# Start-up loads split into early and late parts, with part of the layer-0 modulation weights streamed through the shared slot ring

A Trainium2 kernel in Tile, reviewed for correctness before it was run.

## The reference

~~~python
import jax, jax.numpy as jnp
from jax import lax
import numpy as np
D_MODEL = 2048
BATCH = 1
SEQ = 256
DEPTH = 2
N_MIXERS = 2
N_RWKV = (DEPTH + 1) // 2
N_CONV = DEPTH // 2
HEAD_SIZE = 64
N_HEADS = D_MODEL // HEAD_SIZE
DECAY_LORA = 96
AAA_LORA = 96
VALUE_LORA = 64
GATE_LORA = 256
CONV_WIDTH = 31
FFN_CONV_WIDTH = 3
D_FF = ((8 * D_MODEL // 3 + 127) // 128) * 128
RMS_EPS = 1e-6
LN_EPS = 1e-5
GN_EPS = 64e-5
kernel_name = "rwkv7_conformer_conv_interleaved_adaln"
def rms_norm(z, g, eps=RMS_EPS):
    zf = z.astype(jnp.float32)
    y = zf * lax.rsqrt(jnp.mean(zf * zf, axis=-1, keepdims=True) + eps)
    return (y * g.astype(jnp.float32)).astype(z.dtype)
def layer_norm(z, g, b, eps=LN_EPS):
    zf = z.astype(jnp.float32)
    mu = jnp.mean(zf, axis=-1, keepdims=True)
    var = jnp.mean(jnp.square(zf - mu), axis=-1, keepdims=True)
    y = (zf - mu) * lax.rsqrt(var + eps)
    return (y * g.astype(jnp.float32) + b.astype(jnp.float32)).astype(z.dtype)
def modulate(h, shift, scale):
    return h * (1 + scale[:, None, :]) + shift[:, None, :]
def token_shift(z):
    return jnp.pad(z, ((0, 0), (1, 0), (0, 0)))[:, :-1]
def causal_depthwise_conv(z, w, b):
    K = w.shape[0]
    y = lax.conv_general_dilated(
        z, w[:, None, :].astype(z.dtype), window_strides=(1,),
        padding=((K - 1, 0),), dimension_numbers=("NWC", "WIO", "NWC"),
        feature_group_count=z.shape[-1])
    return y + b
def wkv7_scan(r, decay, k, v, a, b):
    Bsz, T, H, N = r.shape
    def step(S, inp):
        r_t, w_t, k_t, v_t, a_t, b_t = inp
        sa = jnp.einsum('bhij,bhj->bhi', S, a_t)
        S = (S * w_t[:, :, None, :] + sa[..., None] * b_t[:, :, None, :]
             + v_t[..., None] * k_t[:, :, None, :])
        y = jnp.einsum('bhij,bhj->bhi', S, r_t)
        return S, y
    seq_major = lambda z: jnp.moveaxis(z, 1, 0)
    S0 = jnp.zeros((Bsz, H, N, N), jnp.float32)
    _, ys = lax.scan(step, S0, tuple(seq_major(z) for z in (r, decay, k, v, a, b)))
    return jnp.moveaxis(ys, 0, 1)
def rwkv7_time_mix(h, mu, w_rkv, w0, w1, w2, a0, a1, a2, g1, g2, k_k, k_a, r_k,
                   lnx_g, lnx_b, w_o, v_first=None, v0=None, v1=None, v2=None):
    Bsz, T, C = h.shape
    f32 = jnp.float32
    xx = token_shift(h) - h
    x_rkv = h[None] + xx[None] * mu[:3, None, None, :]
    r, k, v = jnp.einsum('nbtc,ncd->nbtd', x_rkv, w_rkv)
    xv = x_rkv[2]
    xw, xa, xg = (h + xx * mu[n] for n in (3, 4, 5))
    log_w = -jax.nn.softplus(-(w0 + jnp.tanh(xw @ w1) @ w2)) - 0.5
    a = jax.nn.sigmoid(a0 + (xa @ a1) @ a2)
    g = jax.nn.sigmoid(xg @ g1) @ g2
    if v_first is not None:
        v = v + (v_first - v) * jax.nn.sigmoid(v0 + (xv @ v1) @ v2)
    heads = lambda z: z.reshape(Bsz, T, N_HEADS, HEAD_SIZE)
    kk = heads(k * k_k).astype(f32)
    kk = kk / jnp.maximum(jnp.linalg.norm(kk, axis=-1, keepdims=True), 1e-12)
    k = k * (1 + (a - 1) * k_a)
    rh, kh, vh, ah = heads(r), heads(k), heads(v), heads(a)
    decay = jnp.exp(-jnp.exp(heads(log_w).astype(f32)))
    y = wkv7_scan(rh.astype(f32), decay, kh.astype(f32), vh.astype(f32),
                  -kk, kk * ah.astype(f32))
    mean = jnp.mean(y, axis=-1, keepdims=True)
    var = jnp.mean(jnp.square(y - mean), axis=-1, keepdims=True)
    y = ((y - mean) * lax.rsqrt(var + GN_EPS)).reshape(Bsz, T, C)
    y = (y * lnx_g.astype(f32) + lnx_b.astype(f32)).astype(h.dtype)
    bonus = (jnp.sum(rh * kh * r_k, axis=-1, keepdims=True) * vh).reshape(Bsz, T, C)
    return ((y + bonus) * g) @ w_o, v
def conformer_conv_module(h, w_pw1, b_pw1, w_dw, b_dw, ln_g, ln_b, w_pw2, b_pw2):
    u = jax.nn.glu(h @ w_pw1 + b_pw1, axis=-1)
    u = causal_depthwise_conv(u, w_dw, b_dw)
    u = jax.nn.silu(layer_norm(u, ln_g, ln_b))
    return u @ w_pw2 + b_pw2
def conv_glu_ffn(h, w_up, w_dw, b_dw, w_down):
    gate, val = jnp.split(h @ w_up, 2, axis=-1)
    gate = causal_depthwise_conv(gate, w_dw, b_dw)
    return (jax.nn.silu(gate) * val) @ w_down
def setup_inputs(seed: int = 0) -> dict:
    key = jax.random.key(seed)
    ks = iter(jax.random.split(key, 64))
    C, F, H, N = D_MODEL, D_FF, N_HEADS, HEAD_SIZE
    def nrm(shape, std):
        return std * jax.random.normal(next(ks), shape, jnp.float32)
    def unif(shape, lo, hi):
        return jax.random.uniform(next(ks), shape, jnp.float32, lo, hi)
    return {
        "x": nrm((BATCH, SEQ, C), 1.0),
        "c": nrm((BATCH, C), 1.0),
        "ada_w": nrm((DEPTH, C, 6 * C), 0.5 * C ** -0.5),
        "ada_b": nrm((DEPTH, 6 * C), 0.01),
        "norm_mix_g": 1.0 + nrm((DEPTH, C), 0.02),
        "norm_ffn_g": 1.0 + nrm((DEPTH, C), 0.02),
        "rwkv_mu": unif((N_RWKV, 6, C), 0.0, 1.0),
        "rwkv_w_rkv": nrm((N_RWKV, 3, C, C), C ** -0.5),
        "rwkv_w0": unif((N_RWKV, C), -6.0, -1.0),
        "rwkv_w1": nrm((N_RWKV, C, DECAY_LORA), C ** -0.5),
        "rwkv_w2": nrm((N_RWKV, DECAY_LORA, C), 0.5 * DECAY_LORA ** -0.5),
        "rwkv_a0": nrm((N_RWKV, C), 0.5),
        "rwkv_a1": nrm((N_RWKV, C, AAA_LORA), C ** -0.5),
        "rwkv_a2": nrm((N_RWKV, AAA_LORA, C), 0.5 * AAA_LORA ** -0.5),
        "rwkv_v0": nrm((N_RWKV - 1, C), 0.5),
        "rwkv_v1": nrm((N_RWKV - 1, C, VALUE_LORA), C ** -0.5),
        "rwkv_v2": nrm((N_RWKV - 1, VALUE_LORA, C), 0.5 * VALUE_LORA ** -0.5),
        "rwkv_g1": nrm((N_RWKV, C, GATE_LORA), C ** -0.5),
        "rwkv_g2": nrm((N_RWKV, GATE_LORA, C), GATE_LORA ** -0.5),
        "rwkv_k_k": 0.85 + nrm((N_RWKV, C), 0.05),
        "rwkv_k_a": 1.0 + nrm((N_RWKV, C), 0.05),
        "rwkv_r_k": nrm((N_RWKV, H, N), 0.1),
        "rwkv_lnx_g": 1.0 + nrm((N_RWKV, C), 0.02),
        "rwkv_lnx_b": nrm((N_RWKV, C), 0.01),
        "rwkv_w_o": nrm((N_RWKV, C, C), C ** -0.5),
        "conv_w_pw1": nrm((N_CONV, C, 2 * C), C ** -0.5),
        "conv_b_pw1": nrm((N_CONV, 2 * C), 0.01),
        "conv_w_dw": nrm((N_CONV, CONV_WIDTH, C), CONV_WIDTH ** -0.5),
        "conv_b_dw": nrm((N_CONV, C), 0.01),
        "conv_ln_g": 1.0 + nrm((N_CONV, C), 0.02),
        "conv_ln_b": nrm((N_CONV, C), 0.01),
        "conv_w_pw2": nrm((N_CONV, C, C), C ** -0.5),
        "conv_b_pw2": nrm((N_CONV, C), 0.01),
        "ffn_w_up": nrm((DEPTH, C, 2 * F), C ** -0.5),
        "ffn_w_dw": nrm((DEPTH, FFN_CONV_WIDTH, F), FFN_CONV_WIDTH ** -0.5),
        "ffn_b_dw": nrm((DEPTH, F), 0.01),
        "ffn_w_down": nrm((DEPTH, F, C), F ** -0.5),
        "final_norm_g": 1.0 + nrm((C,), 0.02),
    }
def reference(x, c, ada_w, ada_b, norm_mix_g, norm_ffn_g,
              rwkv_mu, rwkv_w_rkv, rwkv_w0, rwkv_w1, rwkv_w2, rwkv_a0, rwkv_a1, rwkv_a2,
              rwkv_v0, rwkv_v1, rwkv_v2, rwkv_g1, rwkv_g2, rwkv_k_k, rwkv_k_a, rwkv_r_k,
              rwkv_lnx_g, rwkv_lnx_b, rwkv_w_o,
              conv_w_pw1, conv_b_pw1, conv_w_dw, conv_b_dw, conv_ln_g, conv_ln_b,
              conv_w_pw2, conv_b_pw2,
              ffn_w_up, ffn_w_dw, ffn_b_dw, ffn_w_down, final_norm_g):
    c_act = jax.nn.silu(c)
    v_first = None
    for i in range(DEPTH):
        mod = c_act @ ada_w[i] + ada_b[i]
        sh_m, sc_m, g_m, sh_f, sc_f, g_f = jnp.split(mod, 6, axis=-1)
        h = modulate(rms_norm(x, norm_mix_g[i]), sh_m, sc_m)
        j = i // N_MIXERS
        if i % N_MIXERS == 0:
            if v_first is None:
                out, v_first = rwkv7_time_mix(
                    h, rwkv_mu[j], rwkv_w_rkv[j], rwkv_w0[j], rwkv_w1[j], rwkv_w2[j],
                    rwkv_a0[j], rwkv_a1[j], rwkv_a2[j], rwkv_g1[j], rwkv_g2[j],
                    rwkv_k_k[j], rwkv_k_a[j], rwkv_r_k[j], rwkv_lnx_g[j], rwkv_lnx_b[j],
                    rwkv_w_o[j])
            else:
                out, _ = rwkv7_time_mix(
                    h, rwkv_mu[j], rwkv_w_rkv[j], rwkv_w0[j], rwkv_w1[j], rwkv_w2[j],
                    rwkv_a0[j], rwkv_a1[j], rwkv_a2[j], rwkv_g1[j], rwkv_g2[j],
                    rwkv_k_k[j], rwkv_k_a[j], rwkv_r_k[j], rwkv_lnx_g[j], rwkv_lnx_b[j],
                    rwkv_w_o[j], v_first, rwkv_v0[j - 1], rwkv_v1[j - 1], rwkv_v2[j - 1])
        else:
            out = conformer_conv_module(
                h, conv_w_pw1[j], conv_b_pw1[j], conv_w_dw[j], conv_b_dw[j],
                conv_ln_g[j], conv_ln_b[j], conv_w_pw2[j], conv_b_pw2[j])
        x = x + g_m[:, None, :] * out
        h = modulate(rms_norm(x, norm_ffn_g[i]), sh_f, sc_f)
        x = x + g_f[:, None, :] * conv_glu_ffn(h, ffn_w_up[i], ffn_w_dw[i], ffn_b_dw[i], ffn_w_down[i])
    return rms_norm(x, final_norm_g)
_first_inputs = setup_inputs
def setup_inputs(seed=0):
    import zlib
    import numpy as np
    out = dict(_first_inputs(seed))
    spreads = {}
    factors = {'ada_b': 3.672,
     'norm_mix_g': 7.644,
     'norm_ffn_g': 51.44,
     'rwkv_w1': 62.414,
     'rwkv_w2': 52.894,
     'rwkv_k_k': 200.0,
     'rwkv_k_a': 4.039,
     'rwkv_lnx_g': 200.0,
     'rwkv_lnx_b': 200.0,
     'conv_b_pw1': 200.0,
     'conv_b_dw': 200.0,
     'conv_ln_g': 200.0,
     'conv_ln_b': 200.0,
     'conv_b_pw2': 200.0,
     'ffn_b_dw': 200.0,
     'final_norm_g': 23.378,
     'rwkv_w0': 7.48,
     'conv_w_pw1': 2.888,
     'conv_w_dw': 2.922}
    for name, (base, spread) in spreads.items():
        noise = np.random.default_rng([zlib.crc32(name.encode()), seed]).standard_normal(out[name].shape)
        drawn = base * np.exp(spread * noise) if base else spread * noise
        out[name] = __import__('jax').numpy.asarray(drawn.astype(out[name].dtype))
    for name, factor in factors.items():
        out[name] = (out[name] * factor).astype(out[name].dtype)
    return out
_narrow_inputs = setup_inputs
def setup_inputs(seed=0):
    out = dict(_narrow_inputs(seed))
    wider = {'rwkv_k_k': 3.41,
     'rwkv_lnx_g': 3.94,
     'rwkv_lnx_b': 8.01,
     'conv_b_pw1': 5.01,
     'conv_b_dw': 12.0,
     'conv_ln_g': 12.0,
     'conv_ln_b': 12.0,
     'conv_b_pw2': 12.0,
     'final_norm_g': 3.18}
    for name, times in wider.items():
        mean = out[name].mean()
        out[name] = (mean + times * (out[name] - mean)).astype(out[name].dtype)
    return out
_drawn_inputs = setup_inputs
def setup_inputs(seed=0):
    import zlib
    import numpy as np
    out = dict(_drawn_inputs(seed))
    spreads = {}
    factors = {'conv_ln_g': 2.749, 'conv_ln_b': 5.62, 'conv_b_pw2': 3.851}
    for name, (base, spread) in spreads.items():
        noise = np.random.default_rng([zlib.crc32(name.encode()), seed]).standard_normal(out[name].shape)
        drawn = base * np.exp(spread * noise) if base else spread * noise
        out[name] = __import__('jax').numpy.asarray(drawn.astype(out[name].dtype))
    for name, factor in factors.items():
        out[name] = (out[name] * factor).astype(out[name].dtype)
    return out
~~~

## The kernel before

This version passed the check below.

Parts that the change does not touch are left out, as marked.

~~~python
import heapq
import math
from contextlib import ExitStack
import numpy as np
import concourse.bass as bass
import concourse.tile as tile
from concourse import mybir
from concourse._compat import with_exitstack
F32 = mybir.dt.float32
F32R = mybir.dt.float32r
AF = mybir.ActivationFunctionType
ALU = mybir.AluOpType
PSUM = bass.MemoryType.PSUM
DRAM = bass.MemoryType.DRAM
P = 128
T = 256
C = 2048
KT = C // P
F = 5504
FT = F // P
PARTS = ((0, 15), (15, 29), (29, FT))
SLOT = 260
L = 64
NC_ = T // L
DL = 96
RMS_EPS = 1e-6
LN_EPS = 1e-5
GN_EPS = 64e-5
NS = 44
NT = 26
V0 = 8
RP = 1
PL = 10
PUP = 1.05
PDN = 0.8
VL = 3
RS = (1, 1)
RG1 = 0
VPOOL = 1
SQI = 1
NF = 4
PD = 13
PU = 1.4
BG_K = 1
BG_G = 2
BGT = 10.0
VS = 0.42
V1 = 0.0
VP = 1.0
KM = 10
TPE = (1,)*14+(3,6)
TPO = (2,)*14+(4,5)
LOV = 3
LST = 512
NW = 3
ML = 6
UPP = (0, 0, 0, 0)
DNP = (0, 0, 0, 1)
BGN = 16
BGT2 = 7
WACT = 1
TQ = 2
NWO = 5
WO0 = 11.8
WOP = 6.5
GP = 8
RKP = 1
NG = 12
FP = (1,4,6)
NAQ = 4
AST = 17
AQI = 0
BXL = 5
XP = 99
TME = {mybir.EngineType.PE, mybir.EngineType.DVE, mybir.EngineType.Activation, mybir.EngineType.Pool}
NZ = 2
SLAG = 2
BX = 2
CME = {mybir.EngineType.PE}
KAPPA = math.exp(-0.5)
_PCOLS = [
    ("gam_mix", 2 * KT), ("gam_ffn", 2 * KT), ("gam_fin", KT),
    ("ada_b", 2 * 6 * KT), ("c", KT), ("mu", 6 * KT),
    ("w0", KT), ("a0", KT), ("k_k", KT), ("k_a", KT), ("r_k", KT),
    ("lnx_g", KT), ("lnx_b", KT),
    ("b_pw1", 2 * KT), ("w_cdw", 31 * KT), ("b_cdw", KT), ("cln_g", KT), ("cln_b", KT), ("b_pw2", KT),
    ("w_fdw", 2 * 3 * FT), ("b_fdw", 2 * FT),
]
POFF = {}
_o = 0
for _n, _w in _PCOLS:
    POFF[_n] = _o
    _o += _w
NPC = _o
_CCOLS = [("ident", P), ("bones", P), ("cen", P), ("ones", P), ("bo32", 32), ("sel", P),
          ("strict", T), ("incl", 2 * L), ("smask", T), ("eps", 4), ("e4", 1)]
COFF = {}
_o = 0
for _n, _w in _CCOLS:
    COFF[_n] = (_o, _w)
    _o += _w
NCC = _o
@with_exitstack
def trunk_kernel(ctx: ExitStack, tc: tile.TileContext, a, out):
    nc = tc.nc
    cp = ctx.enter_context(tc.tile_pool(name="cp", bufs=1))
    pool = ctx.enter_context(tc.tile_pool(name="pool", bufs=1))
    pp = ctx.enter_context(tc.tile_pool(name="pp", bufs=1, space=PSUM))
    dp = ctx.enter_context(tc.tile_pool(name="dp", bufs=1, space=DRAM))
    cnt = [0]
    AQ = (nc.sync, nc.gpsimd, nc.scalar)[AQI]
    SQ = (nc.sync, nc.gpsimd, nc.scalar)[SQI]
    def nm(s):
        cnt[0] += 1
        return f"{s}_{cnt[0]}"
    def slot(dt=F32):
        if dt == F32R:
            return pool.tile([P, 2, SLOT], F32R, tag="s2", bufs=NS, name=nm("s"))
        return pool.tile([P, 2, SLOT], F32, tag="s2", bufs=NS, name=nm("s"))
    def slot512():
        return slot().rearrange("p a t -> p (a t)")[:, :2 * T]
    def t1():
        return pool.tile([P, T], F32, tag="t1", bufs=NT, name=nm("t"))
    def raw_tile():
        return pool.tile([P, 2048], F32, tag="raw", bufs=4, name=nm("raw"))
    PB = {"mm": 1, "g": 3, "c": 2, "y": 2}
    cyc = [0]
    def ps(tag=None):
        if tag is None:
            tag = ("mm", "g", "c", "g", "y", "g", "c", "y")[cyc[0] % 8]
            cyc[0] += 1
        return pp.tile([P, 512], F32, tag=tag, bufs=PB[tag], name=nm("ps"))
    def vadd(o, x, y):
        nc.vector.tensor_tensor(out=o, in0=x, in1=y, op=ALU.add)
    def vsub(o, x, y):
        nc.vector.tensor_tensor(out=o, in0=x, in1=y, op=ALU.subtract)
    def vmul(o, x, y):
        nc.vector.tensor_tensor(out=o, in0=x, in1=y, op=ALU.mult)
    def stt(o, x, s, y, op0=ALU.mult, op1=ALU.add):
        nc.vector.scalar_tensor_tensor(out=o, in0=x, scalar=s, in1=y, op0=op0, op1=op1)
    def act(o, i, func=AF.Identity, bias=0.0, scale=1.0):
        nc.scalar.activation(out=o, in_=i, func=func, bias=bias, scale=scale)
    cst = cp.tile([P, NCC], F32, name="cst")
    par = cp.tile([P, NPC], F32, name="par")
    cb = cp.tile([P, C], F32, name="cb")
    nc.sync.dma_start(out=cb, in_=a["cb"])
    nc.sync.dma_start(out=par, in_=a["par"])
    def K(n):
        o, w = COFF[n]
        return cst[:, o:o + w]
    def pc(n, i=0, w=1):
        return par[:, POFF[n] + i:POFF[n] + i + w]
    ident, bones, cen, ones, bo32, sel = (K(n) for n in ("ident", "bones", "cen", "ones", "bo32", "sel"))
    strict = K("strict").rearrange("p (c t) -> p c t", c=NC_)
    incl = K("incl").rearrange("p (c t) -> p c t", c=2)
    eps_rms, eps_ln, eps_gn = (K("eps")[:, i:i + 1] for i in range(3))
    act(cb, cb, AF.Silu)
    md = [cp.tile([P, 6 * KT], F32, name=f"md{i}") for i in range(2)]
    geff = [cp.tile([P, 2 * KT], F32, name=f"geff{i}") for i in range(2)]
    omu = cp.tile([P, 6 * KT], F32, name="omu")
    nkk_c = cp.tile([P, KT], F32, name="nkk_c")
    oka = cp.tile([P, KT], F32, name="oka")
    plc = cp.tile([P, KT, NC_], F32, name="plc")
    def mod(l, piece, f):
        return md[l][:, piece * KT + f:piece * KT + f + 1]
    def ada_load(l, piece, f):
        r = [slot512() for _ in range(4)]
        for q in range(4):
            AQ.dma_start(out=r[q], in_=a["ada"][l, piece, f][:, q * 512:(q + 1) * 512])
        return r
    def ada(l, piece, f, r=None):
        parts = 4 if r else TQ if l == 0 and piece != 5 else 2
        w = C // parts
        if r is None:
            r = raw_tile()
            nc.sync.dma_start(out=r, in_=a["ada"][l, piece, f])
            r = [r[:, q * w:(q + 1) * w] for q in range(parts)]
        for q in range(parts):
            nc.vector.tensor_tensor_reduce(
                out=r[q], in0=r[q], in1=cb[:, q * w:(q + 1) * w], scale=1.0,
                scalar=mod(l, piece, f) if q else pc("ada_b", (l * 6 + piece) * KT + f),
                op0=ALU.mult, op1=ALU.add, accum_out=mod(l, piece, f))
        if piece in (1, 4):
            g = "gam_mix" if piece == 1 else "gam_ffn"
            j = 0 if piece == 1 else KT
            stt(geff[l][:, j + f:j + f + 1], mod(l, piece, f), 1.0, pc(g, l * KT + f), ALU.add, ALU.mult)
    jobs = []
    def bg(n):
        for _ in range(min(n, len(jobs))):
            ada(*jobs.pop(0))
    def split_w(r, k0, k1, step=1024, eng=None):
        w = (k1 - k0) * P
        hi = pool.tile([P, 1024], F32R, tag="hi", bufs=3, name=nm("hi"))
        v = r[:, k0 * P:k1 * P]
        lo = pool.tile([P, 1024], F32R, tag="lo", bufs=3, name=nm("lo"))
        for o in range(0, w, step):
            s = slice(o, min(w, o + step))
            nc.scalar.copy(hi[:, s], v[:, s])
            (eng or nc.vector).tensor_tensor(out=lo[:, s], in0=v[:, s], in1=hi[:, s], op=ALU.subtract)
        return hi, lo
    def mm_pair(acc, hi, lo, j, x, first, last, n=T):
        c = slice(j * P, (j + 1) * P)
# ... lines 203 to 205 left out
    def load_w(src):
        w = src.shape[-1]
        r = raw_tile()
        nc.sync.dma_start(out=r[:, :w], in_=src)
        return r
    def linears(srcs, ops, tag=None, cols=T, eng=None, raws=None, step=1024):
# ... lines 212 to 215 left out
        for k0 in range(0, n, 8):
            k1 = min(n, k0 + 8)
            e = eng[k0 // 8] if isinstance(eng, tuple) else eng
            sp = [split_w(r, k0, k1, step if e is None else LST, e) for r in raws]
            for k in range(k0, k1):
                for acc, (hi, lo) in zip(accs, sp):
# ... lines 222 to 225 left out
    class k_outer:
        def __init__(self, srcs, eng=None):
            self.eng = eng or nc.vector
            self.raws = [load_w(x) for x in srcs]
            self.accs = [ps() for _ in srcs]
# ... lines 231 to 233 left out
        def more(self):
            k0 = 2 * len(self.sp)
            if k0 >= KT:
                return
            hi = pool.tile([P, 1024], F32R, tag="hi", bufs=3, name=nm("hi"))
            lo = pool.tile([P, 1024], F32R, tag="lo", bufs=3, name=nm("lo"))
            for j, r in enumerate(self.raws):
                d, v = slice(2 * j * P, 2 * (j + 1) * P), r[:, k0 * P:(k0 + 2) * P]
                nc.scalar.copy(hi[:, d], v)
                self.eng.tensor_tensor(out=lo[:, d], in0=v, in1=hi[:, d], op=ALU.subtract)
            self.sp.append((hi, lo))
        def feed(self, o):
            k = self.n
            self.n += 1
            hi, lo = self.sp[k // 2]
            for w, q in ((hi, 0), (lo, 0), (hi, 1)):
                for j, acc in enumerate(self.accs):
                    c = slice((2 * j + k % 2) * P, (2 * j + k % 2 + 1) * P)
                    nc.tensor.matmul(acc[:, :T], lhsT=w[:, c], rhs=o[:, q, :T], start=k == 0 and w is hi and q == 0, stop=k == KT - 1 and q == 1)
    def linear_native(r, hs32, tag=None):
        acc = ps(tag)
        n = len(hs32)
        for k in range(n):
            nc.tensor.matmul(acc[:, :T], lhsT=r[:, k * P:(k + 1) * P], rhs=hs32[k], start=k == 0, stop=k == n - 1)
        return acc
    def split_x(src, o):
        nc.scalar.copy(o[:, 0, :T], src)
        vsub(o[:, 1, :T], src, o[:, 0, :T])
    def sq_acc(st, x):
        s = t1()
        act(s, x, AF.Square)
        if st[0] is None:
            st[0] = s
        else:
            vadd(st[0], st[0], s)
    def rstd_of(st):
        p = ps("g")
        nc.tensor.matmul(p[:, :T], lhsT=ones, rhs=st[0], start=True, stop=True)
        s = t1()
        act(s, p[:, :T], AF.Sqrt, bias=eps_rms, scale=1.0 / C)
        r = t1()
        nc.vector.reciprocal(r, s)
        return r
    hs = [slot() for _ in range(KT // 2)]
    def hv(f):
        return hs[f // 2][:, f % 2, :T]
    for i in range(KT // 2):
        nc.sync.dma_start(out=hs[i][:, :, :T], in_=a["xT"][:, 2 * i:2 * i + 2, :])
    nc.sync.dma_start(out=cst, in_=a["cst"])
    st = [None]
    for f in range(KT):
        sq_acc(st, hv(f))
    rstd = rstd_of(st)
    nc.vector.tensor_scalar(out=omu, in0=pc("mu", 0, 6 * KT), scalar1=-1.0, scalar2=1.0, op0=ALU.mult, op1=ALU.add)
    nc.vector.tensor_scalar(out=nkk_c, in0=pc("k_k", 0, KT), scalar1=-1.0, scalar2=None, op0=ALU.mult)
    nc.vector.tensor_scalar(out=oka, in0=pc("k_a", 0, KT), scalar1=-1.0, scalar2=1.0, op0=ALU.mult, op1=ALU.add)
    def xmix(n, f, t):
        act(t, hv(f), scale=omu[:, n * KT + f:n * KT + f + 1])
        stt(t[:, 1:T], hv(f)[:, 0:T - 1], pc("mu", n * KT + f), t[:, 1:T])
    tw = cp.tile([P, T], F32, name="tw")
    ta = cp.tile([P, T], F32, name="ta")
    tg = cp.tile([P, 2, T], F32, name="tg")
    cc = slot512().rearrange("p (k m) -> p k m", k=KT)
    nc.gpsimd.memset(cc, 0.0)
    act(cc[:, :, 0:1], pc("c", 0, KT).unsqueeze(2), AF.Silu)
    kps = [ps(t) for t in ("mm", "g", "g", "g", "c")]
    lwa, lg = ps("c"), ps("y")
    xk, xr, xv32, xvp, kt = [], [], [], [], []
    ahead = {}
    def ada_s(f):
        lw = slot().rearrange("p a t -> p (a t)")[:, :448]
        nc.sync.dma_start(out=lw, in_=a["lw1"][f])
        pa = ps("y")
        for q in range(2):
            r = raw_tile()
            nc.sync.dma_start(out=r, in_=a["ada_s"][f, q])
            for k in range(8):
                g, kk = k % 4, 8 * q + k
                nc.tensor.matmul(pa[32 * g:32 * g + 32, :T], lhsT=cc[:, kk, :], rhs=r[:, k * T:(k + 1) * T],
                                 start=kk < 4, stop=kk >= 12, skip_group_check=True)
        rk = load_w(a["w_k"][f])
        sb = t1()
        nc.scalar.copy(sb, pa[:, :T])
        for j in range(2):
            nc.tensor.matmul(pa[:, 256 + j:257 + j], lhsT=sb[:, j * P:(j + 1) * P], rhs=K("e4"), start=True, stop=True, skip_group_check=True)
        for j in range(2):
            piece = 1 - j
            vadd(mod(0, piece, f), pa[:, 256 + j:257 + j], pc("ada_b", piece * KT + f))
        stt(geff[0][:, f:f + 1], mod(0, 1, f), 1.0, pc("gam_mix", f), ALU.add, ALU.mult)
        ahead[f] = (lw, rk)
    ada_s(0)
    for f in range(KT):
        lwv, rk = ahead.pop(f)
        vmul(hv(f), hv(f), rstd)
        act(hv(f), hv(f), bias=mod(0, 0, f), scale=geff[0][:, f:f + 1])
        if f + 1 < KT:
            ada_s(f + 1)
        s, e = f == 0, f == KT - 1
        x1 = t1()
        xmix(1, f, x1)
        o = slot(F32R)
        split_x(x1, o)
        xk.append(o)
        for k0 in range(0, KM, KM // 2):
            hi, lo = split_w(rk, k0, k0 + KM // 2)
            for m in range(k0, k0 + KM // 2):
                c = slice((m - k0) * P, (m - k0 + 1) * P)
                d = kps[m // 2][:, (m % 2) * T:(m % 2) * T + T]
                nc.tensor.matmul(d, lhsT=hi[:, c], rhs=o[:, 0, :T], start=s and m % 2 == 0, stop=False, skip_group_check=True)
                nc.tensor.matmul(d, lhsT=hi[:, c], rhs=o[:, 1, :T], start=False, stop=False, skip_group_check=True)
                nc.tensor.matmul(d, lhsT=lo[:, c], rhs=o[:, 0, :T], start=False, stop=e, skip_group_check=True)
        xm = [t1() for _ in range(3)]
        for j, n in enumerate((3, 4, 5)):
            xmix(n, f, xm[j])
        nc.tensor.matmul(lwa[:DL, :T], lhsT=lwv[:, 0:DL], rhs=xm[0], start=s, stop=e, skip_group_check=True)
        nc.tensor.matmul(lwa[:DL, T:], lhsT=lwv[:, DL:2 * DL], rhs=xm[1], start=False, stop=e, skip_group_check=True)
        nc.tensor.matmul(lg[:, :T], lhsT=lwv[:, 2 * DL:2 * DL + P], rhs=xm[2], start=s, stop=e, skip_group_check=True)
        nc.tensor.matmul(lg[:, T:], lhsT=lwv[:, 2 * DL + P:2 * DL + 2 * P], rhs=xm[2], start=False, stop=e, skip_group_check=True)
        x0 = t1()
        xmix(0, f, x0)
        o = slot(F32R)
        split_x(x0, o)
        xr.append(o)
        if f % 2 == 0:
            xvp.append(slot())
        xv32.append(xvp[-1][:, f % 2, :T])
        xmix(2, f, xv32[f])
    act(tw[:DL], lwa[:DL, :T], AF.Tanh)
    nc.scalar.copy(ta[:DL], lwa[:DL, T:])
    act(tg.rearrange("p a t -> p (a t)"), lg, AF.Sigmoid)
    for m in range(KM):
        kt.append(t1())
        nc.scalar.copy(kt[m], kps[m // 2][:, (m % 2) * T:(m % 2) * T + T])
    for f in range(KT):
        jobs += [(0, 4, f), (0, 3, f)]
    dAR = dp.tile([KT, P, NC_, 2, L], F32, name="dAR")
    dBK = dp.tile([KT, P, NC_, 2, L], F32, name="dBK")
    dN = dp.tile([P, 2, 32, 32], F32, name="dN")
    dT = dp.tile([P, 2, 32, 32], F32, name="dT")
    dTn = dp.tile([P, 32, 32], F32, name="dTn")
    hrs = [slice(h * L, h * L + L) for h in range(2)]
    def ch(v):
        return v.rearrange("p (c t) -> p c t", c=NC_)
    for f in range(KM, KT):
        acc = linear(a["w_rkv"][1, f], xk, ("mm", "y")[f % 2])
        kt.append(t1())
        nc.scalar.copy(kt[f], acc[:, :T])
        bg(BG_K)
    pslots = []
    def pv(f):
        return pslots[f // 2][:, f % 2, :].rearrange("p (c t) -> p c t", c=NC_)
    rw, rdone = {}, set()
    def r_load(f):
        if f in rdone or f >= KT:
            return
        rdone.add(f)
        rw[f] = load_w(a["w_rkv"][0, f])
    def r_tile(f):
        r_load(f)
        acc = linears(None, xr, ("c", "y")[f % 2], T, None, [rw.pop(f)])[0]
        vmul(pv(f)[:, :, 1:L + 1], ch(acc[:, :T]), pv(f)[:, :, 1:L + 1])
        nc.sync.dma_start(out=dAR[f, :, :, 1, :], in_=pv(f)[:, :, 1:L + 1])
    def step_a(f, rn2, sg):
        g = f % 4
        pb = ps("g")
        nc.tensor.matmul(pb[:, :T], lhsT=sel[32 * g:32 * g + 32], rhs=rn2[32 * g:32 * g + 32], start=True, stop=True)
        cum = t1()
        nc.vector.tensor_tensor_scan(out=cum, data0=K("smask"), data1=sg, initial=0.0, op0=ALU.mult, op1=ALU.add)
        if f % 2 == 0:
            pslots.append(slot())
        pf = pv(f)
        nc.gpsimd.memset(pf[:, :, 0:1], 1.0)
        act(pf[:, :, 1:L + 1], ch(cum), AF.Exp, scale=-KAPPA)
        act(cum, cum, AF.Exp, scale=KAPPA)
        nc.gpsimd.tensor_copy(plc[:, f, :], pf[:, :, L:L + 1].rearrange("p c o -> p (c o)"))
        nk = t1()
        stt(nk, kt[f], nkk_c[:, f:f + 1], pb[:, :T], ALU.mult, ALU.mult)
        return cum, nk
    def step_b(f, pi, nk, av):
        pf = pv(f)
        an, bk = slot(), slot512()
        bk = bk.rearrange("p (c j t) -> p c j t", c=NC_, j=2)
        At, Nt = an[:, 0, :T], an[:, 1, :T]
        Bt, Kt = bk[:, :, 0, :], bk[:, :, 1, :]
        ap = t1()
        vmul(ap, av, pi)
        act(av, av, bias=oka[:, f:f + 1], scale=pc("k_a", f))
        vmul(ch(At), ch(nk), pf[:, :, 0:L])
        stt(Bt, ch(nk), -1.0, ch(ap), ALU.mult, ALU.mult)
        pg = ps("g")
        for c in range(NC_):
# ... lines 425 to 429 left out
        vmul(Kt, ch(kp), ch(pi))
        nc.sync.dma_start(out=dAR[f, :, :, 0, :], in_=ch(At))
        nc.sync.dma_start(out=dBK[f], in_=bk)
        return Nt, pg
    def step_c(f, Nt, pg):
        vmul(Nt, pg[:, :T], K("strict"))
        for h in range(2):
            for b in range(2):
                r0 = h * L + b * 32
                nc.sync.dma_start(
                    out=dN[f * 8 + h * 4:f * 8 + h * 4 + 4, b].rearrange("c s t -> s c t"),
                    in_=ch(Nt)[r0:r0 + 32, :, b * 32:b * 32 + 32])
# ... lines 442 to 449 left out
    for gh in range(2):
        fs = range(8 * gh, 8 * gh + 8)
        sg, av, sqs, rn2 = {}, {}, {}, {}
        for f in fs:
            sqs[f] = t1()
            act(sqs[f], kt[f], AF.Square, scale=pc("k_k", f))
            if f % 4 == 3:
                psn = ps("y")
                for i in range(4):
                    nc.tensor.matmul(psn[32 * i:32 * i + 32, :T], lhsT=bo32, rhs=sqs[f - 3 + i], start=True, stop=True, skip_group_check=True)
                rn = t1()
                act(rn, psn[:, :T], AF.Sqrt)
                nc.vector.tensor_scalar(out=rn, in0=rn, scalar1=1e-12, scalar2=None, op0=ALU.max)
                rn2[f // 4] = t1()
                nc.vector.reciprocal(rn2[f // 4], rn)
        for f in fs:
            l2 = pool.tile([P, T], F32, tag="l2", bufs=2, name=nm("l2"))
            nc.sync.dma_start(out=l2[:DL], in_=a["lw2"][f])
            pw = ps("g")
            nc.tensor.matmul(pw[:, :T], lhsT=l2[:DL, 0:P], rhs=tw[:DL], start=True, stop=True, skip_group_check=True)
            nc.tensor.matmul(pw[:, T:], lhsT=l2[:DL, P:2 * P], rhs=ta[:DL], start=True, stop=True, skip_group_check=True)
            sa = slot()
            sg[f], av[f] = sa[:, 0, :T], sa[:, 1, :T]
            act(sg[f], pw[:, :T], AF.Sigmoid, bias=pc("w0", f))
            act(av[f], pw[:, T:], AF.Sigmoid, bias=pc("a0", f))
        if gh:
            r_more(RG1)
        sa_, sb_ = {}, {}
        for i, f in enumerate(fs):
# ... lines 479 to 485 left out
            if i % RS[gh] == RS[gh] - 1:
                r_more(1)
            if gh == 0 and i % 3 == 2:
                bg(BG_G)
        if gh:
# ... lines 491 to 493 left out
    X = raw_tile()
    X = [X[:, b * 1024:(b + 1) * 1024].rearrange("p (s t) -> p s t", s=32) for b in range(2)]
    for b in range(2):
        SQ.dma_start(out=X[b], in_=dN[:, b])
    Xm = [slot512(), slot512()]
    vt = {}
    def v_tile(f):
        acc = linear_native(vraw.pop(f) if f in vraw else load_w(a["w_rkv"][2, f]), xv32, ("c", "y")[f % 2])
        vt[f] = t1()
        nc.scalar.copy(vt[f], acc[:, :T])
# ... lines 504 to 512 left out
    ld = {}
    tts = [slot512().rearrange("p (c t) -> p c t", c=NC_) for _ in range(4)]
    aris = [[slot512().rearrange("p (c j t) -> p c j t", c=NC_, j=2) for _ in range(2)] for _ in range(4)]
    for t in tts:
        nc.gpsimd.memset(t, 0.0)
# ... lines 518 to 520 left out
    def prep_load(f):
        ari = aris[f % 4]
        bk = slot512().rearrange("p (c j t) -> p c j t", c=NC_, j=2)
        for h, hr in enumerate(hrs):
            nc.sync.dma_start(out=ari[h][hr], in_=dAR[f, hr])
        nc.sync.dma_start(out=bk[hrs[0]], in_=dBK[f, hrs[0]])
        nc.sync.dma_start(out=bk[hrs[1], :, 1, :], in_=dBK[f, hrs[1], :, 0, :])
        nc.sync.dma_start(out=bk[hrs[1], :, 0, :], in_=dBK[f, hrs[1], :, 1, :])
        ld[f] = (ari, bk)
    for s in range(1, 31):
# ... lines 531 to 545 left out
    for b in range(2):
        nc.vector.memset(X[b].rearrange("p s t -> p (s t)")[:, ::33], 1.0)
        SQ.dma_start(out=dT[:, b], in_=X[b])
    for q in range(2):
        xt = slot512().rearrange("p (a b) -> p a b", a=16)
        nc.vector.tensor_copy(xt, X[0][:, :, 16 * q:16 * q + 16].rearrange("p s t -> p t s"))
        SQ.dma_start(out=dTn[:, 16 * q:16 * q + 16], in_=xt)
    def small(tag, w, bufs):
        return pool.tile([P, w], F32, tag=tag, bufs=bufs, name=nm(tag))
    st_, bvs, ycs, sqs = {}, {}, {}, {}
    yo = [None] * KT
    VE = [nc.gpsimd if VPOOL else nc.vector]
# ... lines 558 to 568 left out
    def prep_load2(f):
        tt = tts[f % 4]
        tn = pool.tile([P, NC_, 32], F32, tag="tn", bufs=3, name=nm("tn"))
        for h in range(2):
            rows = slice(f * 8 + h * 4, f * 8 + h * 4 + 4)
            for b in range(2):
                r0 = h * L + b * 32
                nc.sync.dma_start(out=tt[r0:r0 + 32, :, r0:r0 + 32], in_=dT[rows, b].rearrange("c s t -> s c t"))
            nc.sync.dma_start(out=tn[h * L:h * L + 32], in_=dTn[rows].rearrange("c s t -> s c t"))
        ld[f] += (tt, tn)
    def load_gen(f):
# ... lines 580 to 583 left out
    def prep_gen(f):
        ari, bk, tt, tn = ld.pop(f)
        v = vt.pop(f)
        gr = slot512().rearrange("p (h c t) -> p h c t", h=2, c=NC_)
        tk = slot512().rearrange("p (h c t) -> p h c t", h=2, c=NC_)
        uv = slot512().rearrange("p (c h t) -> p c h t", c=NC_, h=2)
        n21 = pool.tile([P, NC_, 2, 32], F32, tag="n21", bufs=2, name=nm("n21"))
        st_[f] = (ari, tt, gr, tk, uv)
        yield 0
        for c in range(NC_):
# ... lines 594 to 596 left out
            for h in range(2):
                nc.tensor.matmul(pg[:, h * P:(h + 1) * P], lhsT=bkc, rhs=ari[h][:, c].rearrange("p j t -> p (j t)"), start=True, stop=True, skip_group_check=True)
            nc.tensor.matmul(pg[:, T:T + P], lhsT=bkc, rhs=ident, start=True, stop=True, skip_group_check=True)
            nc.scalar.copy(n21[:, c], pgv[:, :, 0, 32:64])
            for h in range(2):
                orow = hrs[1 - h]
                vmul(ari[h][orow, c, 0, :], pgv[orow, h, 0, :], strict[orow, 0, :])
            vmul(gr[:, :, c, :], pgv[:, :, 1, :], incl)
            nc.scalar.copy(tk[:, :, c, :], pg[:, T:T + P].rearrange("p (h t) -> p h t", h=2))
            yield PU
        py = ps("g")
        ysb = pool.tile([P, NC_, 32], F32, tag="ysb", bufs=3, name=nm("ys"))
# ... lines 609 to 616 left out
        for h, hr in enumerate(hrs):
            if RKP:
                act(ch(rk)[hr], bk[hr, :, 1 - h, :], scale=pc("r_k", f)[hr])
                nc.gpsimd.tensor_tensor(out=ch(rk)[hr], in0=ch(rk)[hr], in1=ari[h][hr, :, 1, :], op=ALU.mult)
            else:
                stt(ch(rk)[hr], ari[h][hr, :, 1, :], pc("r_k", f)[hr], bk[hr, :, 1 - h, :], ALU.mult, ALU.mult)
        yield PU
        pvt = ps("g")
        for h, hr in enumerate(hrs):
            orow = hrs[1 - h]
            for c in range(NC_):
                cs = slice(c * L, c * L + L)
                nc.tensor.matmul(pvt[orow, cs], lhsT=v[:, cs], rhs=cen[:, hr], start=True, stop=True, skip_group_check=True)
        for h, hr in enumerate(hrs):
            orow = hrs[1 - h]
# ... lines 632 to 638 left out
        for h in range(2):
            r0 = slice(h * L, h * L + 32)
            nc.vector.tensor_copy(tt[r0, :, h * L + 32:h * L + 64], py[r0, :P].rearrange("p (c t) -> p c t", c=NC_))
        yield PU
        pbn = ps("g")
        nc.tensor.matmul(pbn[:, :T], lhsT=bones, rhs=rk, start=True, stop=True)
        bvs[f] = t1()
        vmul(bvs[f], pbn[:, :T], v)
        yield 0
    def chain_gen(f, dt):
        ari, tt, gr, tk, uv = st_.pop(f)
        psy, pch = ps("y"), ps("c")
        for c in range(NC_):
# ... lines 652 to 654 left out
            for h, hr in enumerate(hrs):
                kr = slice(0, P) if c else hrs[1 - h]
                nc.tensor.matmul(pch[hr, wc], lhsT=ari[h][kr, c, 0, :], rhs=uv[kr, c, h, :], start=True, stop=True, skip_group_check=True)
            if c == NC_ - 1 and f + 4 < KT:
                for h in range(2):
                    nc.gpsimd.memset(ari[h][hrs[1 - h], :, 0, :], 0.0)
            W = small("W", L, 4)
            (nc.scalar.copy if WACT else nc.vector.tensor_copy)(W, pch[:, wc])
            if c:
                for h, hr in enumerate(hrs):
                    nc.tensor.matmul(psy[hr, cs], lhsT=uv[:, c, h, :], rhs=ari[h][:, c, 1, :], start=True, stop=False, skip_group_check=True)
            if 0 < c < NC_ - 1:
                Sp = pool.tile([P, 2, L], F32, tag="Sp", bufs=3, name=nm("Sp"))
# ... lines 668 to 673 left out
            if c < NC_ - 1:
                for h, hr in enumerate(hrs):
                    nc.tensor.matmul(pch[hr, wc], lhsT=tk[:, h, c, :], rhs=uv[:, c, h, :], start=True, stop=True, skip_group_check=True)
                for h, hr in enumerate(hrs):
                    if c:
                        stt(uv[hr, c + 1, h, :], pch[hr, wc], plc[hr, f, c:c + 1], Sp[hr, h, :])
                    else:
                        nc.vector.tensor_scalar(out=uv[hr, 1, h, :], in0=pch[hr, wc], scalar1=plc[hr, f, 0:1], scalar2=None, op0=ALU.mult)
            for h, hr in enumerate(hrs):
                nc.tensor.matmul(psy[hr, cs], lhsT=uv[:, c, h, :], rhs=gr[:, h, c, :], start=c == 0, stop=True, skip_group_check=True)
# ... lines 684 to 687 left out
    def gn_gen(fs):
        pvar = ps("g")
        for f in fs:
            g = f % 4
            nc.tensor.matmul(pvar[32 * g:32 * g + 32, :T], lhsT=bo32, rhs=sqs.pop(f), start=True, stop=True, skip_group_check=True)
        rn, rn2 = t1(), t1()
        rows = slice(32 * (fs[0] % 4), 32 * (fs[-1] % 4) + 32)
        act(rn[rows], pvar[rows, :T], AF.Sqrt, bias=eps_gn[rows], scale=1.0 / L)
        nc.vector.reciprocal(rn2[rows], rn[rows])
        yield 2 * PU
        for f in fs:
            g = f % 4
            bv, yc = bvs.pop(f), ycs.pop(f)
            g2 = pool.tile([P, 2, P], F32, tag="l2", bufs=2, name=nm("g2"))
            nc.sync.dma_start(out=g2, in_=a["lg2"][f])
            pgt = ps("g")
            for j in range(2):
# ... lines 705 to 708 left out
            pb = ps("g")
            nc.tensor.matmul(pb[:, :T], lhsT=sel[32 * g:32 * g + 32], rhs=rn2[32 * g:32 * g + 32], start=True, stop=True)
            vmul(yc, yc, pb[:, :T])
            act(yc, yc, bias=pc("lnx_b", f), scale=pc("lnx_g", f))
            eng = nc.gpsimd if f < GP else nc.vector
            eng.tensor_tensor(out=yc, in0=yc, in1=bv, op=ALU.add)
            eng.tensor_tensor(out=yc, in0=yc, in1=gt, op=ALU.mult)
            yo[f] = slot(F32R)
            nc.scalar.copy(yo[f][:, 0, :T], yc)
# ... lines 718 to 722 left out
    def x_load(f):
        if xs[f // 2] is None:
            xs[f // 2] = slot()
            nc.sync.dma_start(out=xs[f // 2][:, :, :T], in_=a["xT"][:, f - f % 2:f - f % 2 + 2, :])
    def wo_gen(m):
        x_load(m)
# ... lines 729 to 736 left out
    def bg_gen(n):
        for i in range(n):
            bg(1)
            yield BGT if i < BGN else BGT2
    heap, seq = [], [0]
    def at(t, g):
# ... lines 743 to 765 left out
    def operand(l, which, f):
        o = slot(F32R)
        g, sh = geff[l][:, which * KT + f:which * KT + f + 1], mod(l, 3 * which, f)
        act(o[:, 0, :T], xview(f), scale=g)
        stt(o[:, 1, :T], xview(f), g, o[:, 0, :T], ALU.mult, ALU.subtract)
        nc.scalar.copy(o[:, 0, T:T + 2], sh.to_broadcast([P, 2]))
        vsub(o[:, 1, T:T + 2], sh.to_broadcast([P, 2]), o[:, 0, T:T + 2])
# ... lines 773 to 775 left out
    def w_o(f):
        return linear(a["w_o"][f][:, C // 2:], yo[KT // 2:]) if f < NWO else linear(a["w_o"][f], yo)
    waccs = [w_o(f) for f in range(3)]
    ops = []
    for f in range(KT):
        x_load(f)
        if f >= max(NG, NWO):
            ada(0, 2, f)
        acc = waccs[f] if f < 3 else w_o(f)
        stt(xview(f), acc[:, :T], mod(0, 2, f), xview(f))
        ops.append(operand(0, 1, f))
        sq_acc(st, xview(f))
    def column(acc):
        t = pool.tile([P, 1], F32, tag="col", bufs=4, name=nm("col"))
        nc.scalar.copy(t, acc[:, T:T + 1])
        return t
    def ffn(l, st, ops, nops):
# ... lines 793 to 796 left out
        def half(k, pat):
            return tuple(nc.gpsimd if l == 0 and pat[(2 * k + i) % len(pat)] else None for i in range(2))
        def pace(x):
            owed[0] += x
            bg(int(owed[0]))
            owed[0] -= int(owed[0])
        for f0, f1 in PARTS:
            hid = []
            for f in range(f0, f1):
# ... lines 806 to 809 left out
                cacc = t1()
                wc = POFF["w_fdw"] + (l * FT + f) * 3
                act(cacc, g, bias=pc("b_fdw", l * FT + f), scale=par[:, wc + 2:wc + 3])
                for d in (1, 2):
                    stt(cacc[:, d:], g[:, :T - d], par[:, wc + 2 - d:wc + 3 - d], cacc[:, d:])
                act(cacc, cacc, AF.Silu)
                pvl = linear(up(FT + f), ops, None, T + 2, half(2 * f + 1, UPP))
                v = t1()
                vmul(v, pvl[:, :T], rstd)
                stt(cacc, v, column(pvl), cacc, ALU.add, ALU.mult)
                o = slot(F32R)
                split_x(cacc, o)
# ... lines 822 to 847 left out
    def padd(o, x, y):
        nc.gpsimd.tensor_tensor(out=o, in0=x, in1=y, op=ALU.add)
    def stats(f):
        o = ds[f][:, 0, :]
        if f == 0:
            pm = ps("g")
            nc.tensor.matmul(pm[:, :T], lhsT=ones, rhs=o, start=True, stop=True)
            act(nref, pm[:, :T], scale=-1.0 / P)
        if f < NZ:
            vadd(o, o, nref)
        act(ds[f][:, 1, :], o, AF.Square)
        for q in range(2):
            for h in range(2):
                nc.tensor.matmul(pstat[:, 2 * q + h:2 * q + h + 1], lhsT=ds[f][:, q, h * P:(h + 1) * P], rhs=ones[:, 0:1],
                                 start=f == 0 and q == 0 and h == 0, stop=f == KT - 1, skip_group_check=True)
    def tap(f, d):
        return par[:, POFF["w_cdw"] + f * 31 + 30 - d:POFF["w_cdw"] + f * 31 + 31 - d]
    def on_pe(f):
        return (1,) + tuple(range(TPO[f] + 2, TPO[f] + TPE[f] + 1))
    def diags(f):
        dg = [t1() for _ in range((TPE[f] + 1) // 2)]
        dg = [t[:, j * P:(j + 1) * P] for t in dg for j in range(2)]
        for i, d in enumerate(on_pe(f)):
            act(dg[i], ident, scale=tap(f, d))
        return dg
    def taps(f, u, us, dg):
        n, m = TPE[f], TPO[f]
        pcv = ps("c")
        for i, d in enumerate(on_pe(f)):
            q = d if i else 0
            nc.tensor.matmul(pcv[:, q:T], lhsT=dg[i], rhs=us[:, 4 + q - d:4 + T - d], start=i == 0, stop=i == n - 1)
        o, o2, b = ds[f][:, 0, :], t1(), ds[f][:, 1, :]
# ... lines 880 to 886 left out
        rest = list(range(n + m + 1, 31))
        x = BX if f < KT - 1 else BXL
        h = (len(rest) + 1) // 2 + x
        for i in range(h):
            d = rest[i]
            stt(b[:, d:], u[:, :T - d], tap(f, d), b[:, d:])
            if i == 2 * x:
                stt(o, pcv[:, :T], pc("b_cdw", f), o2, ALU.add, ALU.add)
            if i >= 2 * x and h + i - 2 * x < len(rest):
                d = rest[h + i - 2 * x]
                stt(o[:, d:], u[:, :T - d], tap(f, d), o[:, d:])
        vadd(o, o, b)
    mv = cp.tile([P, 8], F32, name="mv")
    def evac(f, pg, pa):
        bias = [pool.tile([P, 1], F32, tag="col", bufs=4, name=nm("col")) for _ in range(2)]
        s = t1()
        vadd(bias[1], pg[:, T:T + 1], pc("b_pw1", KT + f))
        vmul(pg[:, :T], pg[:, :T], rstd)
        act(s, pg[:, :T], AF.Sigmoid, bias=bias[1])
        u = ps("y")
        us = slot()[:, 0, :]
        nc.gpsimd.memset(us[:, 0:4], 0.0)
        vadd(bias[0], pa[:, T:T + 1], pc("b_pw1", f))
        vmul(pa[:, :T], pa[:, :T], rstd)
        stt(u[:, :T], pa[:, :T], bias[0], s, ALU.add, ALU.mult)
        nc.scalar.copy(us[:, 4:], u[:, :T])
        act(ds[f][:, 1, :], u[:, :T], scale=tap(f, 0))
        return f, u, us
    mv = cp.tile([P, 8], F32, name="mv")
    mean, var, r, mr = (mv[:, 2 * i:2 * i + 2] for i in range(4))
    late = None
    with tc.manual_schedule(engines=CME):
        for f in range(KT):
            e0, e1 = (nc.gpsimd if i >= LOV else nc.vector for i in (2 * f, 2 * f + 1))
            pg = linear(a["w_pw1"][KT + f], ops, "g", T + 2, e0, LST)
            if late:
# ... lines 923 to 1009 left out
def _consts():
# ... lines 1011 to 1031 left out
    put("strict", np.tile(strict[:, None], (1, NC_, 1)))
    put("incl", np.tile(incl[:, None], (1, 2, 1)))
    put("smask", np.tile((np.arange(T) % L != 0)[None], (P, 1)))
    put("e4", (i % 32 == 0)[:, None])
    put("eps", np.tile(np.array([RMS_EPS, LN_EPS, GN_EPS, 0.0])[None], (P, 1)))
# ... lines 1037 to 1080 left out
def kernel(**inputs):
# ... lines 1082 to 1085 left out
    aps = {n: nc.dram_tensor(n, v.shape, F32, kind="ExternalInput").ap() for n, v in arrays.items()}
    out = nc.dram_tensor("out", (P, KT, T), F32, kind="ExternalOutput").ap()
# ... lines 1088 to 1093 left out
~~~

## The change

The first RWKV phase should start sooner by loading only the parameters and constants it needs. The columns of `par` and `cst` are reordered so that this early set is a prefix. The remaining columns and the `cb` vector are fetched near the end of the first channel loop, and the small preparations that depend on them move after it. For the first ten channel tiles, the second half of the `ada_s` weights goes into four free `s2` slots instead of a `raw` buffer, so loads can run further ahead.

~~~diff
--- before.py
+++ after.py
@@ -75,13 +75,14 @@
 TME = {mybir.EngineType.PE, mybir.EngineType.DVE, mybir.EngineType.Activation, mybir.EngineType.Pool}
 NZ = 2
 SLAG = 2
 BX = 2
+SLF = 10
 CME = {mybir.EngineType.PE}
 KAPPA = math.exp(-0.5)
 _PCOLS = [
-    ("gam_mix", 2 * KT), ("gam_ffn", 2 * KT), ("gam_fin", KT),
-    ("ada_b", 2 * 6 * KT), ("c", KT), ("mu", 6 * KT),
+    ("gam_mix", 2 * KT), ("ada_b", 2 * 6 * KT), ("c", KT), ("mu", 6 * KT),
+    ("gam_ffn", 2 * KT), ("gam_fin", KT),
     ("w0", KT), ("a0", KT), ("k_k", KT), ("k_a", KT), ("r_k", KT),
     ("lnx_g", KT), ("lnx_b", KT),
     ("b_pw1", 2 * KT), ("w_cdw", 31 * KT), ("b_cdw", KT), ("cln_g", KT), ("cln_b", KT), ("b_pw2", KT),
     ("w_fdw", 2 * 3 * FT), ("b_fdw", 2 * FT),
@@ -91,16 +92,18 @@
 for _n, _w in _PCOLS:
     POFF[_n] = _o
     _o += _w
 NPC = _o
-_CCOLS = [("ident", P), ("bones", P), ("cen", P), ("ones", P), ("bo32", 32), ("sel", P),
-          ("strict", T), ("incl", 2 * L), ("smask", T), ("eps", 4), ("e4", 1)]
+NPE = POFF["gam_ffn"]
+_CCOLS = [("ones", P), ("eps", 4), ("e4", 1), ("ident", P), ("bones", P), ("cen", P), ("bo32", 32), ("sel", P),
+          ("strict", T), ("incl", 2 * L), ("smask", T)]
 COFF = {}
 _o = 0
 for _n, _w in _CCOLS:
     COFF[_n] = (_o, _w)
     _o += _w
 NCC = _o
+NCE = COFF["ident"][0]
 @with_exitstack
 def trunk_kernel(ctx: ExitStack, tc: tile.TileContext, a, out):
     nc = tc.nc
     cp = ctx.enter_context(tc.tile_pool(name="cp", bufs=1))
@@ -142,10 +145,10 @@
         nc.scalar.activation(out=o, in_=i, func=func, bias=bias, scale=scale)
     cst = cp.tile([P, NCC], F32, name="cst")
     par = cp.tile([P, NPC], F32, name="par")
     cb = cp.tile([P, C], F32, name="cb")
-    nc.sync.dma_start(out=cb, in_=a["cb"])
-    nc.sync.dma_start(out=par, in_=a["par"])
+    nc.sync.dma_start(out=par[:, :NPE], in_=a["par"][:, :NPE])
+    nc.sync.dma_start(out=cst[:, :NCE], in_=a["cst"][:, :NCE])
     def K(n):
         o, w = COFF[n]
         return cst[:, o:o + w]
     def pc(n, i=0, w=1):
@@ -153,9 +156,8 @@
     ident, bones, cen, ones, bo32, sel = (K(n) for n in ("ident", "bones", "cen", "ones", "bo32", "sel"))
     strict = K("strict").rearrange("p (c t) -> p c t", c=NC_)
     incl = K("incl").rearrange("p (c t) -> p c t", c=2)
     eps_rms, eps_ln, eps_gn = (K("eps")[:, i:i + 1] for i in range(3))
-    act(cb, cb, AF.Silu)
     md = [cp.tile([P, 6 * KT], F32, name=f"md{i}") for i in range(2)]
     geff = [cp.tile([P, 2 * KT], F32, name=f"geff{i}") for i in range(2)]
     omu = cp.tile([P, 6 * KT], F32, name="omu")
     nkk_c = cp.tile([P, KT], F32, name="nkk_c")
@@ -278,16 +280,13 @@
     def hv(f):
         return hs[f // 2][:, f % 2, :T]
     for i in range(KT // 2):
         nc.sync.dma_start(out=hs[i][:, :, :T], in_=a["xT"][:, 2 * i:2 * i + 2, :])
-    nc.sync.dma_start(out=cst, in_=a["cst"])
     st = [None]
     for f in range(KT):
         sq_acc(st, hv(f))
     rstd = rstd_of(st)
     nc.vector.tensor_scalar(out=omu, in0=pc("mu", 0, 6 * KT), scalar1=-1.0, scalar2=1.0, op0=ALU.mult, op1=ALU.add)
-    nc.vector.tensor_scalar(out=nkk_c, in0=pc("k_k", 0, KT), scalar1=-1.0, scalar2=None, op0=ALU.mult)
-    nc.vector.tensor_scalar(out=oka, in0=pc("k_a", 0, KT), scalar1=-1.0, scalar2=1.0, op0=ALU.mult, op1=ALU.add)
     def xmix(n, f, t):
         act(t, hv(f), scale=omu[:, n * KT + f:n * KT + f + 1])
         stt(t[:, 1:T], hv(f)[:, 0:T - 1], pc("mu", n * KT + f), t[:, 1:T])
     tw = cp.tile([P, T], F32, name="tw")
@@ -304,13 +303,20 @@
         lw = slot().rearrange("p a t -> p (a t)")[:, :448]
         nc.sync.dma_start(out=lw, in_=a["lw1"][f])
         pa = ps("y")
         for q in range(2):
-            r = raw_tile()
-            nc.sync.dma_start(out=r, in_=a["ada_s"][f, q])
+            if q and f < SLF:
+                r = [slot512() for _ in range(4)]
+                for j in range(4):
+                    nc.sync.dma_start(out=r[j], in_=a["ada_s"][f, q][:, 2 * j * T:2 * (j + 1) * T])
+                r = [r[k // 2][:, (k % 2) * T:(k % 2 + 1) * T] for k in range(8)]
+            else:
+                r = raw_tile()
+                nc.sync.dma_start(out=r, in_=a["ada_s"][f, q])
+                r = [r[:, k * T:(k + 1) * T] for k in range(8)]
             for k in range(8):
                 g, kk = k % 4, 8 * q + k
-                nc.tensor.matmul(pa[32 * g:32 * g + 32, :T], lhsT=cc[:, kk, :], rhs=r[:, k * T:(k + 1) * T],
+                nc.tensor.matmul(pa[32 * g:32 * g + 32, :T], lhsT=cc[:, kk, :], rhs=r[k],
                                  start=kk < 4, stop=kk >= 12, skip_group_check=True)
         rk = load_w(a["w_k"][f])
         sb = t1()
         nc.scalar.copy(sb, pa[:, :T])
@@ -357,8 +363,15 @@
         if f % 2 == 0:
             xvp.append(slot())
         xv32.append(xvp[-1][:, f % 2, :T])
         xmix(2, f, xv32[f])
+        if f == KT - 3:
+            nc.sync.dma_start(out=par[:, NPE:], in_=a["par"][:, NPE:])
+            nc.sync.dma_start(out=cst[:, NCE:], in_=a["cst"][:, NCE:])
+            nc.sync.dma_start(out=cb, in_=a["cb"])
+    nc.vector.tensor_scalar(out=nkk_c, in0=pc("k_k", 0, KT), scalar1=-1.0, scalar2=None, op0=ALU.mult)
+    nc.vector.tensor_scalar(out=oka, in0=pc("k_a", 0, KT), scalar1=-1.0, scalar2=1.0, op0=ALU.mult, op1=ALU.add)
+    act(cb, cb, AF.Silu)
     act(tw[:DL], lwa[:DL, :T], AF.Tanh)
     nc.scalar.copy(ta[:DL], lwa[:DL, T:])
     act(tg.rearrange("p a t -> p (a t)"), lg, AF.Sigmoid)
     for m in range(KM):
~~~

## The check

The check is the build for the chip, then a run in the instruction-level simulator with its race detector on. The run must end, and the outputs must be finite and agree with the reference within bounds. The ways it can end:

A. it passes
B. a data race: two accesses to the same memory (SBUF, PSUM or DRAM) that nothing orders, a PSUM bank conflict among them
C. a semaphore race: a wait that different increments can meet, or an increment or clear that is not ordered with a wait and can change what the wait sees
D. deadlock or hang: instructions wait on each other for ever, whether the build finds the cycle, the simulator stops, or the run times out
E. NaN or inf turns up in an output or on the way
F. wrong values: finite, but they differ from the reference by more than the check allows
G. a read of memory that was never written or still holds another tile's data, or an access out of bounds
H. the build refuses the kernel: no space, an operand or instruction that the hardware rules do not allow, or a check of the builder such as low-precision accumulation
I. the chip stops the program with an error

## The review, before the run

**Reads before the late loads (highest risk).** The late DMAs are issued in trip `f == KT - 3`, so everything earlier in code order must stay inside the two prefixes.
- `NPE = POFF["gam_ffn"]` is 32 + 192 + 16 + 96 = 336. It covers `gam_mix`, `ada_b`, `c` and `mu`.
- `NCE = COFF["ident"][0]` is 128 + 4 + 1 = 133. It covers `ones`, `eps` and `e4`.

The early readers are as follows.
- `rstd_of` reads `ones` and `eps_rms`.
- The `omu` instruction and `xmix` read `mu`.
- The `cc` activation reads `c`.
- `ada_s` reads `K("e4")`, `pc("ada_b", piece * KT + f)` and `pc("gam_mix", f)`.

All of these are in the prefixes. The `nkk_c` and `oka` instructions read `k_k` and `k_a`, which are late, and they now sit after the loop. Their consumers are `step_a` and `step_b`, later still. `bones`, `sel`, `bo32`, `smask` and `strict` are first used after the loop.

**`cb`.** Its only shown readers are `act(cb, cb, AF.Silu)` and `ada`. `jobs` is filled after the loop and `bg` first runs in the `KM..KT` loop. The DMA, then `act(cb, cb, AF.Silu)`, then `ada` is the code order, and Tile orders all three.

**Ordering on `par` and `cst`.** Early and late writes touch disjoint columns. If tracking were coarser than columns, the late DMA would wait for earlier readers and trips 14 and 15 would wait for it. That costs time, but every edge still follows code order.

**Slots of tag `s2` (44).** At `ada_s(f+1)` inside trip f the live set has these parts:
- `hs`, 8 - f//2
- `cc`, 1
- `lw`, 2
- `xk` and `xr`, f each
- `xvp`, ceil(f/2)
- the four new tiles while f+1 < 10

The largest case with the new tiles is f = 8: 4 + 1 + 2 + 8 + 8 + 4 + 4 = 31. The old peak near f = 15 has no new tiles: `hs[7]`, one `lw`, 16 + 16 + 8, and `cc` if it is counted, which is 43. Since `SLF = 10` ends the extra use early, the ring never overflows in code order. First writes of one tag keep code order, so running ahead cannot give a later tile the slot an earlier one needs.

**Tag `raw` (4).** The worst case for f + 1 ≥ 10 is the old one: `rk(f)`, two `ada_s` buffers and `rk(f+1)`, which is 4. For f + 1 < 10 it is 3.

**Indexing of the split load.** Tile j receives source columns 2jT to 2(j+1)T, which is 512 columns, exactly the width of `slot512()`. Chunk k is read from `r[k // 2]` at `(k % 2) * T`, which is source column kT as before. The unsplit branch builds the same list of eight views. The padding columns 512 to 519 are not read.

**PSUM.** `pa`, its four quadrant groups and `start=kk < 4` are unchanged. The order of matmuls within each group is the same, so the sums are the same. `lg` still holds one `y` bank and `pa` rotates through the other.

**Alignment and space.** `ident` now starts at column 133, which is byte 532. That is a multiple of 4, which is all an fp32 operand needs by the alignment rule on the Trainium skill's SBUF page. Total `NPC` and `NCC` are unchanged, so SBUF use is unchanged.

**Semaphores.** Tile generates all of them here, and the change adds only ordinary DMAs on `nc.sync`.

**Least trust: the host packing of `par`.** It is in lines not shown. If it concatenated arrays in a literal order, the reordered `_PCOLS` would shift columns and give wrong values. The constants are packed by name: `put("e4", ...)` comes before `put("eps", ...)`, although `eps` came first in the old table. `POFF` is keyed by name, so name-based packing of `par` is very likely too.

Chances: A 93%, B 1%, C 0.5%, D 1.5%, E 0.5%, F 1.5%, G 1%, H 1%, I 0%.

Forecast: A.

## The result

The version passed the check. It also gave the right result on a Trainium2 chip.

## Which parts matter

Each of these was run through the same check:

- the change without its part at lines 282 to 289 (from `nc.sync.dma_start(out=cst, in_=a["cst"])`) of the kernel before: read memory that it had not written, or went out of bounds ("RuntimeError: Attempt to read data for sbuf tensor par_67 (id: 7) accessed memory that's uninitialized")
- the change without its part at lines 308 to 361 (from `r = raw_tile()`) of the kernel before: was refused by the build ("  line 1087, in kernel: with tile.TileContext(nc, schedule_with_timeline_sim=True) as tc:")

## Why

The version holds because every reader that precedes the late loads in code order stays inside the two early prefixes, and every other reader now comes after them.

**Columns of `par` and `cst`.** `NPE = POFF["gam_ffn"]` is 32 + 192 + 16 + 96 = 336, which covers `gam_mix`, `ada_b`, `c` and `mu`. `NCE = COFF["ident"][0]` is 128 + 4 + 1 = 133, which covers `ones`, `eps` and `e4`. `rstd_of`, `omu`, `xmix`, the `cc` activation and `ada_s` read nothing else of the two tiles. The rest arrives in trip `f == KT - 3`, which is trip 13.

**`nkk_c` and `oka`.** They read `k_k` and `k_a`. `k_k` starts at 336 + 32 + 16 + 16 + 16 = 416, past the prefix. The change moves both instructions behind the loop, after the late DMA. The run that kept the old lines 282 to 289 kept these reads ahead of that DMA. It failed with "Attempt to read data for sbuf tensor par_67 (id: 7) accessed memory that's uninitialized". Tile follows code order and cannot supply a write that comes later in the code, so the move is required.

**`cb`.** The DMA in trip 13, `act(cb, cb, AF.Silu)` after the loop, and the reads in `ada` stand in that order. `jobs` is filled after the activation, and the first `bg(BG_K)` is in the `KM` to `KT` loop. Leaving the activation in its old place would have read an unwritten tile (not run).

**The second run.** Leaving out the part at lines 308 to 361 removes two things together: the split of the `ada_s` load, and the late loads with the moved instructions. Without the latter, `cb`, `nkk_c` and `oka` have no write at all but still have readers. A tile gets its slot at its first write, so a refusal by the build fits. The printed tool line gives only the place, the `tile.TileContext` line, so the exact reason is not settled. This run does not test the slot split alone.

**Tag `s2`, 44 slots.** At `ada_s(f + 1)` in trip 8, the last trip with the four extra tiles, 31 are live: 4 of `hs`, `cc`, 2 of `lw`, 8 + 8 of `xk` and `xr`, 4 of `xvp`, and 4 new. The four are last read by matmuls inside the same `ada_s` call, so a tile first written after that call that needed their slots would wait only on work earlier in code order. The tiles that stay live reach 40 at the end of trip 15, or 41 with `hs[7]`. Neither figure depends on the change.

**Tag `raw`, 4 slots.** `rk(f)` is still unread when `ada_s(f + 1)` runs. The count is therefore 4 with both halves in `raw`, and 3 where the second half goes to `s2`.

**Indices of the split load.** Tile `j` holds source columns from `2 * j * T` on, and chunk `k` is `r[k // 2]` at `(k % 2) * T`, which is column `k * T` as before. A wrong halving could have given finite but wrong modulation values (not run).

**Host packing.** The lines that pack `par` are left out, but the outputs agree with the reference, so the packed columns match the new `POFF` and `COFF`.

No run shows a time, so whether the start became faster is not settled.

## On a chip

The run in the simulator has one timing of the loads, with the race detector on, while on the chip DMAs are not ordered against each other and only a completed semaphore shows that data has landed, as the Trainium skill's page "DMA: Bandwidth & Descriptors" states. Here the chip also gave the right result. Nothing shown says how fast either version runs there.

## The review in hindsight

The review was right. The deciding step was its first one: it worked out `NPE` as 336 and `NCE` as 133, listed each reader ahead of trip `KT - 3`, and noted that `nkk_c` and `oka` read late columns and "now sit after the loop". The run that kept them early failed on a read of unwritten `par`; the message names the tile, and by the code these two instructions are its readers.

One argument is weaker than it sounds: "Since `SLF = 10` ends the extra use early, the ring never overflows in code order". With the extra tiles in every trip, the count at `ada_s(15)` in trip 14 would be 1 + 1 + 2 + 14 + 14 + 7 + 4 = 43, still within 44. By count, the limit of 10 is not what keeps the ring safe (not run). The conclusion about the slots stands.

The place of least trust, the packing of `par`, was reasonable to name, since those lines are left out. The order of `put("e4", ...)` before `put("eps", ...)` was useful printed evidence that the constants are packed by name.

## What to carry to other kernels

When one load is split into an early and a late part, compute the boundary column and list every instruction that reads the tile ahead of the late load in code order. Small preparation instructions count too: leaving them in their old place was enough to read unwritten memory here. When a run leaves out a part that holds two changes, do not take its failure as evidence about either one alone.
